# A change to a kernel

A Trainium2 kernel in Tile. Each change is traced through the code before it is run; then its result is given, and at the end why.

## The inputs

From the reference program:

~~~python
D_MODEL = 2048
BATCH = 1
SEQ = 256
DEPTH = 2
CONV_DIM = 512
CONV_K = 3
MLA_HEADS = 8
QK_NOPE = 128
QK_ROPE = 64
QK_HEAD = QK_NOPE + QK_ROPE
V_DIM = 128
MLA_DIM = MLA_HEADS * V_DIM
Q_LORA = 512
KV_LORA = 256
ROPE_THETA = 10000.0
Q_BLOCK = 128
RWKV_HEADS = 8
RWKV_N = 64
RWKV_DIM = RWKV_HEADS * RWKV_N
DECAY_LORA = 64
A_LORA = 64
RWKV_SHIFT_SIZES = (RWKV_DIM, DECAY_LORA, RWKV_DIM, RWKV_DIM, A_LORA)
RWKV_SHIFT_DIM = 3 * RWKV_DIM + DECAY_LORA + A_LORA
RWKV_GN_EPS = 64e-5
MIX_DIM = CONV_DIM + MLA_DIM + RWKV_DIM
IN_SIZES = (CONV_DIM, CONV_DIM, CONV_DIM, CONV_DIM,
            Q_LORA, KV_LORA, QK_ROPE, MLA_DIM,
            RWKV_SHIFT_DIM, RWKV_DIM)
IN_TOTAL = sum(IN_SIZES)
LN_EPS = 1e-5
RMS_EPS = 1e-6
DEEPNORM_ALPHA = (2 * DEPTH) ** 0.25
DEEPNORM_BETA = (8 * DEPTH) ** -0.25
kernel_name = "hybrid_conv_mla_rwkv7_deepnorm"
_drawn_inputs = setup_inputs
def setup_inputs(seed: int = 0) -> dict:
    key = jax.random.key(seed)
    ks = jax.random.split(key, 24)
    n = lambda i, shape: jax.random.normal(ks[i], shape, jnp.float32)
    L = DEPTH
    x = n(0, (BATCH, SEQ, D_MODEL))
    positions = (jnp.arange(SEQ, dtype=jnp.int32)[None, :]
                 + jax.random.randint(ks[1], (BATCH, 1), 0, 4096, dtype=jnp.int32))
    return {
        "x": x,
        "positions": positions,
        "w_in": n(2, (L, D_MODEL, IN_TOTAL)) * D_MODEL ** -0.5,
        "conv_w": n(3, (L, CONV_K, CONV_DIM)) * CONV_K ** -0.5,
        "q_norm_g": 1.0 + 0.02 * n(4, (L, Q_LORA)),
        "w_uq": n(5, (L, Q_LORA, MLA_HEADS * QK_HEAD)) * Q_LORA ** -0.5,
        "kv_norm_g": 1.0 + 0.02 * n(6, (L, KV_LORA)),
        "w_ukv": n(7, (L, KV_LORA, MLA_HEADS * (QK_NOPE + V_DIM))) * KV_LORA ** -0.5,
        "rwkv_mu": jax.random.uniform(ks[8], (L, RWKV_SHIFT_DIM), jnp.float32),
        "rwkv_w0": 0.3 * n(9, (L, RWKV_DIM)),
        "rwkv_w2": n(10, (L, DECAY_LORA, RWKV_DIM)) * 0.5 * DECAY_LORA ** -0.5,
        "rwkv_a0": 0.3 * n(11, (L, RWKV_DIM)),
        "rwkv_a2": n(12, (L, A_LORA, RWKV_DIM)) * 0.5 * A_LORA ** -0.5,
        "rwkv_k_k": 0.85 + 0.05 * n(13, (L, RWKV_DIM)),
        "rwkv_k_a": 1.0 + 0.05 * n(14, (L, RWKV_DIM)),
        "rwkv_r_k": 0.1 * n(15, (L, RWKV_HEADS, RWKV_N)),
        "rwkv_gn_g": 1.0 + 0.02 * n(16, (L, RWKV_DIM)),
        "rwkv_gn_b": 0.02 * n(17, (L, RWKV_DIM)),
        "w_out": n(18, (L, MIX_DIM, D_MODEL)) * MIX_DIM ** -0.5 * DEEPNORM_BETA,
        "ln_g": 1.0 + 0.02 * n(19, (L, D_MODEL)),
        "ln_b": 0.02 * n(20, (L, D_MODEL)),
    }
def setup_inputs(seed=0):
    import zlib
    import numpy as np
    out = dict(_drawn_inputs(seed))
    spreads = {}
    factors = {'q_norm_g': 8.0,
     'kv_norm_g': 8.0,
     'rwkv_w0': 3.236,
     'rwkv_w2': 5.567,
     'rwkv_k_k': 8.0,
     'rwkv_k_a': 6.001,
     'rwkv_gn_g': 8.0,
     'rwkv_gn_b': 8.0}
    for name, (base, spread) in spreads.items():
        noise = np.random.default_rng([zlib.crc32(name.encode()), seed]).standard_normal(out[name].shape)
        drawn = base * np.exp(spread * noise) if base else spread * noise
        out[name] = __import__('jax').numpy.asarray(drawn.astype(out[name].dtype))
    for name, factor in factors.items():
        out[name] = (out[name] * factor).astype(out[name].dtype)
    return out
~~~

## The kernel

This version passes the check below. Parts that the changes do not touch are left out, as marked.

~~~python
import math
from contextlib import ExitStack
import numpy as np
import concourse.bass as bass
import concourse.tile as tile
from concourse import mybir
from concourse._compat import with_exitstack
F32 = mybir.dt.float32
F32R = mybir.dt.float32r
I32 = mybir.dt.int32
AF = mybir.ActivationFunctionType
ALU = mybir.AluOpType
AX = mybir.AxisListType
P = 128
D = 2048
S = 256
L = 2
NKC = D // P
N4 = 6
NC4 = 5
AHEAD = 1500
N8 = 9
HEADS = 8
ALPHA = float((2 * L) ** 0.25)
SCALE = float(192.0 ** -0.5)
KAPPA = float(math.exp(-0.5))
LN_EPS = 1e-5
RMS_EPS = 1e-6
GN_EPS = 64e-5
C_CB, C_CC, C_CH, C_CG = 0, 512, 1024, 1536
C_CQ, C_CKV, C_KPE, C_MG = 2048, 2560, 2816, 2880
C_R = 3904
C_WD = C_R + 512
C_K = C_WD + 64
C_V = C_K + 512
C_AD = C_V + 512
C_RG = C_AD + 64
Q_CONV, Q_QG, Q_KVG, Q_MUR, Q_MUWA, Q_MUK, Q_MUV = 0, 12, 16, 18, 22, 23, 27
Q_W0, Q_A0, Q_KK, Q_KA, Q_RK, Q_GNG, Q_GNB, Q_LNG, Q_LNB = 31, 35, 39, 43, 47, 51, 55, 59, 75
NQ = 91
K_ID, K_BONE, K_ONE, K_GM, K_CM, K_IF, K_SG, K_W = 0, 128, 256, 384, 512, 896, 897, 898
GROUPS = ["k", "r", "a", "v", "cc", "ch", "cb", "cg", "cq", "rg", "mg0", "mg1"]
COLS = {
# ... lines 44 to 48 left out
def constants():
    c = np.zeros((P, K_W), np.float32)
    i = np.arange(P)
    c[:, K_ID:K_ID + P] = np.eye(P)
    c[:, K_BONE:K_BONE + P] = (i[:, None] // 64) == (i[None, :] // 64)
    c[:, K_ONE:K_ONE + P] = 1.0
    s, t = i[:, None] % 64, np.arange(64)[None, :]
    c[:, K_GM:K_GM + 64] = s < t
    c[:, K_GM + 64:K_GM + 128] = s <= t
    caus = np.where(i[None, :] <= i[:, None], 0.0, -1e30)
    c[:, K_CM:K_CM + 128] = caus
    c[:, K_CM + 256:K_CM + 384] = caus
# ... lines 61 to 63 left out
    e = np.broadcast_to(np.eye(32, dtype=np.float32).reshape(1, 1024), (64, 1024))
    return c, e
def lay_out(inp):
    inp = {k: np.asarray(v) for k, v in inp.items()}
    idx = np.concatenate([np.arange(c, c + w) for g in GROUPS for c, w in COLS[g]])
    w = inp["w_in"][:, :, idx].reshape(L, NKC, P, len(GROUPS), 512)
    o = {"x": inp["x"], "positions": inp["positions"]}
    o["xT"] = inp["x"][0].T.reshape(NKC, P, S).transpose(1, 0, 2)
    o["w_in"] = w.transpose(0, 3, 2, 1, 4)
    o["w_out"] = inp["w_out"].reshape(L, NKC, P, 4, 512).transpose(0, 3, 2, 1, 4)
    q = inp["w_uq"].reshape(L, 4, P, 4, 2, 192)
# ... lines 75 to 81 left out
    o["par"] = np.concatenate([r.reshape(L, -1, P) for r in rows], 1).transpose(2, 0, 1)
    o["wa"] = np.concatenate([inp["rwkv_w2"], inp["rwkv_a2"]], 1)
    o["gb"] = np.stack([inp["ln_g"], inp["ln_b"]], 1)
    o["cst"], o["eye32"] = constants()
    return {k: np.ascontiguousarray(v) for k, v in o.items()}
@with_exitstack
def hybrid_layers(ctx: ExitStack, tc: tile.TileContext, x, positions, xT, w_in, w_out, w_uq, w_ukv, par, wa_in, gb_in,
                  cst, eye32, out, taps=None, depth=L):
    nc = tc.nc
    taps = taps or {}
    PSUM = bass.MemoryType.PSUM
    cp = ctx.enter_context(tc.tile_pool(name="cp", bufs=1))
    pp = ctx.enter_context(tc.tile_pool(name="pp", bufs=4, space=PSUM))
    pm = ctx.enter_context(tc.tile_pool(name="pm", bufs=4, space=PSUM))
    wr = ctx.enter_context(tc.tile_pool(name="wr", bufs=3))
    wh = ctx.enter_context(tc.tile_pool(name="wh", bufs=4))
    sl = ctx.enter_context(tc.tile_pool(name="sl", bufs=1))
    sm = ctx.enter_context(tc.tile_pool(name="sm", bufs=2))
    dr = ctx.enter_context(tc.tile_pool(name="dr", bufs=1, space=bass.MemoryType.DRAM))
    V, A, G, T = nc.vector, nc.scalar, nc.gpsimd, nc.tensor
    def tap(name, ap):
        if name in taps:
            nc.sync.dma_start(taps[name], ap)
    def after(inst, earlier):
        tc.add_manual_dep(inst.ins, earlier.ins.name,
                          mybir.DependencyInfo(mybir.DependencyClass.NoSync, mybir.DependencyReason.DATA),
                          reason="loads no earlier than needed")
    cs = cp.tile([P, K_W], F32, tag="cs", name="cs")
    first_cs = nc.gpsimd.dma_start(cs, cst)
    ident = cs[:, K_ID:K_ID + P]
    bones = cs[:, K_BONE:K_BONE + P]
    ones = cs[:, K_ONE:K_ONE + P]
    gmask = cs[:, K_GM:K_GM + P]
    def slot(tag, name, shape=(P, 4, S), bufs=1, dt=F32):
        return sl.tile(list(shape), dt, tag=tag, name=name, bufs=bufs)
    def s4(name, shape=(P, 4, S)):
        return slot("s4", name, shape, N4)
    def c4(name, shape=(P, 4, S), dt=F32):
        return slot("c4", name, shape, NC4, dt)
    def s8(name, shape=(P, 8, S), dt=F32):
        return slot("s8", name, shape, N8, dt)
    def pair(name):
        return s8(name, (P, 2, 4, S), F32R)
    hl = lambda tiles, kc: (tiles[kc // 4][:, 0, kc % 4, :], tiles[kc // 4][:, 1, kc % 4, :])
    hl2 = lambda tiles, kc: (tiles[kc // 4][:, 0, kc % 4:kc % 4 + 2, :], tiles[kc // 4][:, 1, kc % 4:kc % 4 + 2, :])
    def split_in(hi, lo, src):
        A.copy(hi, src)
        V.tensor_tensor(lo, src, hi.bitcast(F32), ALU.subtract)
    xres = x
    xs = [pair(f"x0_{g}") for g in range(4)]
    def load_x(k0, n):
        xt = c4(f"xt0_{k0}", (P, n, S))
        nc.sync.dma_start(xt, xT[:, k0:k0 + n, :])
        with tc.high_priority():
            for j in range(0, n, 2):
                m = min(2, n)
                t, at = xs[(k0 + j) // 4], (k0 + j) % 4
                split_in(t[:, 0, at:at + m, :], t[:, 1, at:at + m, :], xt[:, j:j + m, :])
    pars = cp.tile([P, L, NQ], F32, tag="pars", name="pars")
    first_par = nc.gpsimd.dma_start(pars, par)
    def load_params(l):
        pq = pars[:, l, :]
        pc = cp.tile([P, 29], F32, tag=f"pc{l}", name=f"pc{l}")
        V.tensor_scalar(pc[:, 0:13], pq[:, Q_MUR:Q_MUR + 13], -1.0, 1.0, ALU.mult, ALU.add)
        V.tensor_scalar(pc[:, 13:21], pq[:, Q_W0:Q_W0 + 8], 0.5, None, ALU.mult)
        V.tensor_scalar(pc[:, 21:25], pq[:, Q_KA:Q_KA + 4], 0.5, None, ALU.mult)
        V.tensor_scalar(pc[:, 25:29], pq[:, Q_KA:Q_KA + 4], -0.5, 1.0, ALU.mult, ALU.add)
        col = lambda j: pq[:, j:j + 1] if j < NQ else pc[:, j - NQ:j - NQ + 1]
        return dict(col=col, om=NQ - Q_MUR, hw=NQ + 13, ha=NQ + 17, hk=NQ + 21, ok=NQ + 25)
    posi = sm.tile([P, S], I32, tag="rs", name="posi", bufs=2)
    first_pos = nc.gpsimd.dma_start(posi, positions[0:1, :].to_broadcast([P, S]))
    cosT = cp.tile([P, S], F32, tag="cosT", name="cosT")
    sinT = cp.tile([P, S], F32, tag="sinT", name="sinT")
    def rope_tables():
        ang = sm.tile([P, S], F32, tag="rt", name="ang")
        nn = sm.tile([P, S], F32, tag="rt", name="nn")
        V.tensor_copy(ang, posi)
        V.tensor_scalar(ang, ang, cs[:, K_IF:K_IF + 1], None, ALU.mult)
        magic = 12582912.0
        V.tensor_scalar(nn, ang, float(np.float32(1.0 / (2 * math.pi))), magic, ALU.mult, ALU.add)
        V.tensor_scalar(nn, nn, magic, None, ALU.subtract)
        c1 = 6.28125
        c2 = float(np.float32(np.round((2 * math.pi - c1) * 2 ** 20) / 2 ** 20))
        c3 = float(np.float32(2 * math.pi - c1 - c2))
        for c in (c1, c2, c3):
            V.scalar_tensor_tensor(ang, nn, -c, ang, ALU.mult, ALU.add)
        lim = 3.1415925
        V.tensor_scalar(ang, ang, lim, -lim, ALU.min, ALU.max)
        A.activation(sinT, ang, AF.Sin, scale=cs[:, K_SG:K_SG + 1])
        V.scalar_tensor_tensor(nn, ang, -1.0, ang, ALU.mult, ALU.min)
        V.tensor_scalar(nn, nn, math.pi / 2, None, ALU.add)
        A.activation(cosT, nn, AF.Sin)
    running, done = [], set()
    def run(gen):
        running.append(gen)
    def tick(n=1):
        for _ in range(n):
            for g in list(running):
                if next(g, "end") == "end":
                    running.remove(g)
    def until(name):
        while name not in done:
            yield
    def finish(name):
        while name not in done:
            assert running
            tick()
    def split_w(raw, name):
        nk, n = raw.shape[1:]
        k = 1024 // n if n == 256 else 2
        hi = wh.tile([P, k, 1024 // k], F32R, tag="hi", name=f"hi_{name}")
        lo = wh.tile([P, k, 1024 // k], F32R, tag="lo", name=f"lo_{name}")
        with tc.high_priority(AHEAD):
            A.copy(hi[:, 0:nk, 0:n], raw)
            V.tensor_tensor(lo[:, 0:nk, 0:n], raw, hi[:, 0:nk, 0:n].bitcast(F32), ALU.subtract)
        return hi, lo
    def rsqrt(dst, src, scale, ep, shape, name):
        v = sm.tile([P] + shape, F32, tag="nv", name=f"nv_{name}", bufs=1)
        w = sm.tile([P] + shape, F32, tag="rt", name=f"nw_{name}")
        V.tensor_scalar(v, src, scale, ep, ALU.mult, ALU.add)
        A.activation(dst, v, AF.Sqrt)
        V.reciprocal(dst, dst)
        V.tensor_tensor(w, dst, dst, ALU.mult)
        V.scalar_tensor_tensor(w, w, -0.5, v, ALU.mult, ALU.mult)
        V.scalar_tensor_tensor(dst, w, 1.5, dst, ALU.add, ALU.mult)
    def inv_root(dst, v, shape, name):
        w = sm.tile([P] + shape, F32, tag="nr", name=f"nr_{name}")
        V.tensor_scalar(dst.bitcast(I32), v.bitcast(I32), -0.5, float(0x5F3759DF), ALU.mult, ALU.add)
        for _ in range(3):
            V.tensor_tensor(w, dst, dst, ALU.mult)
            V.scalar_tensor_tensor(w, w, -0.5, v, ALU.mult, ALU.mult)
            V.scalar_tensor_tensor(dst, w, 1.5, dst, ALU.add, ALU.mult)
    def mm3(o, lh, ll, rh, rl, first, last):
        m = T.matmul(o, lh, rh, start=first, stop=False, skip_group_check=True)
        T.matmul(o, lh, rl, start=False, stop=False, skip_group_check=True)
        T.matmul(o, ll, rh, start=False, stop=last, skip_group_check=True)
        return m
    def weights(src, n, k0, nk, name):
        raw = wr.tile([P, 4, n] if n < 512 else [P, 4, 512], F32, tag="raw", name=f"w_{name}")
        nc.sync.dma_start(raw[:, 0:nk], src[:, k0:k0 + nk, :])
        d = 4 if n == 256 else 2
        return [(k0 + k, split_w(raw[:, k:min(k + d, nk)], f"{name}_{k}")) for k in range(0, nk, d)]
    def in_group(l, xs, name):
        ps = [pp.tile([P, 2, S], F32, tag="acc", name=f"u_{name}{l}_{i}") for i in range(2)]
        first = l == 0 and name == GROUPS[0]
        steps = [(0, 1), (1, 1), (2, 2)] + [(k, 4) for k in (4, 8, 12)] if first else [(k, 4) for k in (0, 4, 8, 12)]
        for k0, step in steps:
            if first:
                load_x(k0, step)
            for k2, (hi, lo) in weights(w_in[l, GROUPS.index(name)], 512, k0, step, f"{name}{l}_{k0}"):
                for kc in range(k2, min(k2 + 2, k0 + step)):
                    k = kc - k2
                    for b in range(4):
                        m = mm3(ps[b // 2][:, b % 2, :], hi[:, k, b * P:(b + 1) * P], lo[:, k, b * P:(b + 1) * P],
                            *hl(xs, kc), kc == 0 and b % 2 == 0, kc == NKC - 1)
                        if first and kc == 2 and b == 0:
                            for d in (first_cs, first_par, first_pos):
                                after(d, m)
                if not (first and k0 < 2):
                    tick()
        return [ps[0][:, 0, :], ps[0][:, 1, :], ps[1][:, 0, :], ps[1][:, 1, :]], ps
    def gate(ps2, name):
        th = sm.tile([P, 2, S], F32, tag="b2", name=f"th_{name}", bufs=3)
        with tc.high_priority(AHEAD):
            A.activation(th, ps2, AF.Tanh, scale=0.5)
        sg = sm.tile([P, 2, S], F32, tag="b2", name=f"sg_{name}", bufs=3)
        with tc.high_priority(AHEAD):
            V.scalar_tensor_tensor(sg, th, 1.0, ps2, ALU.add, ALU.mult)
        return sg
    UNITS = [(h, c) for c in range(4) for h in range(HEADS)]
    def shift_mix(pq, dst, u, mcol):
        col = pq["col"]
        with tc.high_priority(AHEAD):
            A.activation(dst, u, AF.Identity, scale=col(mcol + pq["om"]))
            V.scalar_tensor_tensor(dst[:, 1:S], u[:, 0:S - 1], col(mcol), dst[:, 1:S], ALU.mult, ALU.add)
    chunks = lambda a: a.rearrange("p (c t) -> p c t", t=64)
    halves = [slice(0, 64), slice(64, 128)]
    def rwkv(l, pq, u, t):
        yield from until(f"k{l}")
        yield from rwkv_k(l, pq, t, u["k"][0])
        yield from until(f"r{l}")
        yield from rwkv_r(l, pq, t, u["r"][0])
        yield from until(f"a{l}")
        yield from rwkv_decay(l, pq, t, u["a"][0][0])
        yield from rwkv_scale(l, pq, t)
        yield from rwkv_products(l, t)
        inv = rwkv_inverse(l, t)
        while f"v{l}" not in done:
            next(inv)
            yield
        yield from rwkv_v(l, pq, t, u["v"][0])
        fill = rwkv_pairs(l, t)
        while True:
            a, b = next(inv, "end"), next(fill, "end")
            if a == b == "end":
                break
            yield
        yield from rwkv_chain(l, t)
        done.add(f"chain{l}")
        yield from rwkv_norm(l, pq, t)
        yield from until(f"rg{l}")
        yield from rwkv_gate(l, t, u["rg"][1])
    def rwkv_k(l, pq, st, uk):
        col = pq["col"]
        kx, ksq, kkn, rn = s4(f"kx{l}"), s4(f"ksq{l}"), s4(f"kkn{l}"), s4(f"rn{l}")
        for b in range(4):
            shift_mix(pq, kx[:, b, :], uk[b], Q_MUK + b)
            if b % 2:
                yield
        for b in range(4):
            A.activation(kkn[:, b, :], kx[:, b, :], AF.Identity, scale=col(Q_KK + b))
            A.activation(ksq[:, b, :], kkn[:, b, :], AF.Square)
            if b % 2:
                yield
        for b2 in range(2):
            pn = pm.tile([P, 2, S], F32, tag="m", name=f"pn{l}_{b2}")
            T.matmul(pn, bones, ksq[:, 2 * b2:2 * b2 + 2, :], start=True, stop=True)
            V.tensor_scalar(rn[:, 2 * b2:2 * b2 + 2, :], pn, 1e-24, None, ALU.max)
        yield
        A.activation(rn, rn, AF.Sqrt)
        V.reciprocal(rn, rn)
        yield
        V.tensor_tensor(kkn, kkn, rn, ALU.mult)
        st.update(kx=kx, kkn=kkn)
    def rwkv_r(l, pq, st, ur):
        rx = s4(f"rx{l}")
        for b in range(4):
            shift_mix(pq, rx[:, b, :], ur[b], Q_MUR + b)
            if b % 2:
                yield
        st["rx"] = rx
    def rwkv_decay(l, pq, st, us):
        col = pq["col"]
        wa = sm.tile([P, 512], F32, tag="b2", name=f"wa{l}", bufs=3)
        nc.scalar.dma_start(wa, wa_in[l])
        wa_x = sm.tile([P, S], F32, tag="rs", name=f"wax{l}", bufs=2)
        shift_mix(pq, wa_x, us, Q_MUWA)
        A.activation(wa_x[0:64, :], wa_x[0:64, :], AF.Tanh)
        cuma = s8(f"cuma{l}", (P, 4, 4, 96))
        cumb = s8(f"cumb{l}", (P, 4, 4, 96))
        V.memset(cuma[:, :, :, 0:32], 0.0)
        V.memset(cumb[:, :, :, 0:32], 0.0)
        tha = s4(f"tha{l}")
        yield
        for b in range(4):
            pw = pm.tile([P, S], F32, tag="m", name=f"pw{l}_{b}")
            T.matmul(pw, wa[0:64, b * P:(b + 1) * P], wa_x[0:64, :], start=True, stop=True)
            A.activation(cuma[:, b, :, 32:96], pw.rearrange("p (c t) -> p c t", c=4), AF.Tanh,
                         scale=0.5, bias=col(pq["hw"] + b))
            pa = pm.tile([P, S], F32, tag="m", name=f"pa{l}_{b}")
            T.matmul(pa, wa[64:128, b * P:(b + 1) * P], wa_x[64:128, :], start=True, stop=True)
            A.activation(tha[:, b, :], pa, AF.Tanh, scale=0.5, bias=col(pq["ha"] + b))
            if b % 2:
                yield
        ca = cuma.rearrange("p b c t -> p (b c) t")
        cb = cumb.rearrange("p b c t -> p (b c) t")
        V.tensor_scalar(ca[:, :, 32:96], ca[:, :, 32:96], 0.5, 0.5, ALU.mult, ALU.add)
        for d in (1, 2, 4, 8, 16, 32):
            V.tensor_tensor(cb[:, :, 32:96], ca[:, :, 32:96], ca[:, :, 32 - d:96 - d], ALU.add)
            ca, cb = cb, ca
            yield
        pe = slot("pe", f"pe{l}", (P, 16, 65))
        V.memset(pe[:, :, 0:1], 1.0)
        A.activation(pe[:, :, 1:65], ca[:, :, 32:96], AF.Exp, scale=-KAPPA)
        pinv = s4(f"pinv{l}")
        A.activation(pinv.rearrange("p b (c t) -> p (b c) t", t=64), ca[:, :, 32:96], AF.Exp, scale=KAPPA)
        st.update(pe=pe, pinv=pinv, tha=tha)
        yield
    def rwkv_scale(l, pq, st):
        col = pq["col"]
        kx, kkn, rx, tha, pe, pinv = (st[k] for k in ("kx", "kkn", "rx", "tha", "pe", "pinv"))
        kp = s4(f"kp{l}")
        for b in range(4):
            A.activation(kp[:, b, :], tha[:, b, :], AF.Identity, scale=col(pq["hk"] + b), bias=col(pq["ok"] + b))
# ... lines 356 to 378 left out
    def rwkv_v(l, pq, st, uv):
        rx = st["rx"]
        vx = s4(f"vx{l}")
        for b in range(4):
            shift_mix(pq, vx[:, b, :], uv[b], Q_MUV + b)
            if b % 2:
                yield
        bon = s4(f"bon{l}")
        for b2 in range(2):
            pb = pm.tile([P, 2, S], F32, tag="m", name=f"pb{l}_{b2}")
            T.matmul(pb, bones, rx[:, 2 * b2:2 * b2 + 2, :], start=True, stop=True)
            V.tensor_tensor(bon[:, 2 * b2:2 * b2 + 2, :], pb, vx[:, 2 * b2:2 * b2 + 2, :], ALU.mult)
            yield
        st["bon"], st["vx"] = bon, vx
    def rwkv_products(l, st):
        ar, bk = st["ar"], st["bk"]
        gs = [s8(f"gs{l}_{i}", (P, 2, HEADS, P)) for i in range(2)]
        for c in range(4):
            cc = slice(c * 64, (c + 1) * 64)
            for par in range(2):
                r = halves[par]
                pg = pm.tile([P, 4, P], F32, tag="m", name=f"pg{l}_{c}_{par}")
                for b in range(4):
                    T.matmul(pg[:, b, :].rearrange("p (q t) -> p q t", q=2), bk[r, b * 4 + c, :], ar[r, b, :, cc],
                             start=True, stop=True)
                gv = gs[c // 2][:, c % 2].rearrange("p (b q) t -> p b q t", q=2)[:, :, par, :]
                st["mark"] = V.tensor_tensor(gv, pg, gmask.unsqueeze(1).to_broadcast([P, 4, P]), ALU.mult)
            yield
        st["gs"] = gs
        col, rx, kp = params[l]["col"], st["rx"], st["kp"]
        for b in range(4):
            V.scalar_tensor_tensor(rx[:, b, :], rx[:, b, :], col(Q_RK + b), kp[:, b, :], ALU.mult, ALU.mult)
    def rwkv_inverse(l, st):
        gs = st["gs"]
        bd = dr.tile([64, 32, 32], F32, tag=f"bd{l}", name=f"bd{l}")
        for par in range(2):
            for k in range(2):
                r = slice(par * 64 + k * 32, par * 64 + k * 32 + 32)
                u0 = (par * 2 + k) * 16
                for i in range(2):
                    src = gs[i].rearrange("p c (b q) t -> p c b q t", q=2)[r, :, :, par, k * 32:k * 32 + 32]
                    nc.sync.dma_start(bd[u0 + 8 * i:u0 + 8 * i + 8].rearrange("(c b) i j -> i c b j", b=4), src)
        bt = s4(f"bt{l}", (64, 32, 32))
        nc.sync.dma_start(bt, bd)
        xi = s4(f"xi{l}", (64, 32, 32))
        after(nc.sync.dma_start(xi, eye32.rearrange("p (i j) -> p i j", j=32)), st["mark"])
        yield
        yield
        yield
        n = 0
        for j in range(31, 0, -1):
            w = 32 - j
            tm = sm.tile([64, j, w], F32, tag="rt", name=f"tm{l}_{j}")
            V.tensor_tensor(tm, bt[:, 0:j, j:j + 1].to_broadcast([64, j, w]),
                            xi[:, j:j + 1, j:32].to_broadcast([64, j, w]), ALU.mult)
            V.tensor_tensor(xi[:, 0:j, j:32], xi[:, 0:j, j:32], tm, ALU.add)
            n += 1
# ... lines 436 to 438 left out
        xd = dr.tile([64, 32, 32], F32, tag=f"xd{l}", name=f"xd{l}")
        nc.sync.dma_start(xd, xi)
        xq = s4(f"xq{l}", (P, 4, 4, 64))
        xt1 = sm.tile([P, 4, 4, 32], F32, tag="s", name=f"xt1{l}")
        V.memset(xq, 0.0)
        yield
        for par in range(2):
            for k in range(2):
                r = slice(par * 64 + k * 32, par * 64 + k * 32 + 32)
                u0 = (par * 2 + k) * 16
                nc.sync.dma_start(xq[r, :, :, k * 32:k * 32 + 32],
                                    xd[u0:u0 + 16].rearrange("(c b) i j -> i c b j", b=4))
        yield
        yield
        for par in range(2):
# ... lines 454 to 456 left out
        zs = sm.tile([P, 16, 32], F32, tag="pts", name=f"zs{l}")
        for par in range(2):
            a0_, b0_ = par * 64, par * 64 + 32
            pz = pm.tile([P, 16, 32], F32, tag="m", name=f"pz{l}_{par}")
            for c in range(4):
                for b in range(4):
                    T.matmul(pz[b0_:b0_ + 32, c * 4 + b, :], gs[c // 2][a0_:a0_ + 32, c % 2, 2 * b + par, 32:64],
                             xt1[a0_:a0_ + 32, c, b, :], start=True, stop=True)
            V.tensor_copy(zs[b0_:b0_ + 32], pz[b0_:b0_ + 32])
        yield
        for par in range(2):
            a0_, b0_ = par * 64, par * 64 + 32
            px = pm.tile([P, 16, 32], F32, tag="m", name=f"px{l}_{par}")
            for c in range(4):
                for b in range(4):
                    T.matmul(px[a0_:a0_ + 32, c * 4 + b, :], zs[b0_:b0_ + 32, c * 4 + b, :],
                             xq[b0_:b0_ + 32, c, b, 32:64], start=True, stop=True)
            V.tensor_copy(xq[a0_:a0_ + 32, :, :, 32:64].rearrange("p c b t -> p (c b) t"), px[a0_:a0_ + 32])
        yield
        st["xq"] = xq
    def rwkv_pairs(l, st):
# ... lines 478 to 480 left out
        for b2 in range(2):
            for par in range(2):
                r = halves[par]
                pk = pm.tile([P, 2, 4, 64], F32, tag="m", name=f"pk{l}_{b2}_{par}")
                for bb in range(2):
                    for c in range(4):
                        T.transpose(pk[:, bb, c, :], bk[r, (b2 * 2 + bb) * 4 + c, :], ident[r, r])
                for bb in range(2):
                    A.copy(hv(bkt, slice(0, 128), b2 * 2 + bb, par), pk[:, bb])
            yield
        uvt = s8(f"uvt{l}", (P, 4, HEADS, 64))
        for b2 in range(2):
            for par in range(2):
                r, o = halves[par], halves[1 - par]
                pv = pm.tile([P, 2, 4, 64], F32, tag="m", name=f"pv{l}_{b2}_{par}")
                for bb in range(2):
                    for c in range(4):
                        T.matmul(pv[o, bb, c, :], vx[r, b2 * 2 + bb, c * 64:(c + 1) * 64], ident[r, r],
                                 start=True, stop=True)
                for bb in range(2):
# ... lines 501 to 504 left out
        for c2 in range(2):
            pq_ = pm.tile([P, 2, 4, 64], F32, tag="m", name=f"pq{l}_{c2}")
# ... lines 507 to 517 left out
    def rwkv_chain(l, st):
        gs, xq, uvt, bkt, qs, ar, pe = (st[k] for k in ("gs", "xq", "uvt", "bkt", "qs", "ar", "pe"))
        y = s4(f"y{l}", (P, 2, HEADS, 64))
        rs = halves
        state = None
        def out(c, state):
            cc = slice(c * 64, (c + 1) * 64)
            yr = halves[c % 2]
            for par in range(2):
                py = pm.tile([P, 4, 64], F32, tag="m", name=f"py{l}_{c}_{par}")
                for b in range(4):
                    h = 2 * b + par
                    T.matmul(py[yr, b, :], gs[c // 2][:, c % 2, h, 64:128], uvt[:, c, h, :], start=True, stop=state is None)
                    if state is not None:
                        T.matmul(py[yr, b, :], ar[rs[par], b, 1, cc], state[rs[par], b, :], start=False, stop=True)
                A.copy(y[:, c // 2].rearrange("p (b q) t -> p b q t", q=2)[yr, :, par, :], py[yr])
        for c in range(4):
# ... lines 535 to 537 left out
            else:
                pr_ = pm.tile([P, 4, 64], F32, tag="m", name=f"prh{l}_{c}")
# ... lines 540 to 545 left out
            pu = pm.tile([P, 4, 64], F32, tag="m", name=f"pu{l}_{c}")
# ... lines 547 to 556 left out
            if c < 3:
                pst = pm.tile([P, 4, 64], F32, tag="m", name=f"pst{l}_{c}")
# ... lines 559 to 576 left out
    def rwkv_norm(l, pq, st):
# ... lines 578 to 580 left out
        mean = sm.tile([P, 16], F32, tag="gm", name=f"gm{l}")
# ... lines 582 to 587 left out
        var = sm.tile([P, 16], F32, tag="gv", name=f"gv{l}")
        V.tensor_reduce(var, sq, AX.X, ALU.add)
        rs_ = sm.tile([P, 16], F32, tag="grs", name=f"grs{l}", bufs=1)
# ... lines 591 to 596 left out
        for b2 in range(2):
            pt = pm.tile([P, 2, S], F32, tag="m", name=f"pt{l}_{b2}")
# ... lines 599 to 610 left out
    def rwkv_gate(l, st, urg):
        yy = st["yy"]
        st["mr"] = pair(f"mr{l}")
        for b2 in range(2):
            bs = slice(b2 * 2, b2 * 2 + 2)
            sg = gate(urg[b2], f"rg{l}_{b2}")
            V.scalar_tensor_tensor(yy[:, bs, :], sg, 0.5, yy[:, bs, :], ALU.mult, ALU.mult)
            split_in(*hl2([st["mr"]], b2 * 2), yy[:, bs, :])
            yield
    def latent(l, pq, u, t):
        col = pq["col"]
        yield from until(f"a{l}")
        t["kpe"] = slot("kpe", f"kpe{l}", (P, S))
        with tc.high_priority(AHEAD):
            rope(t["kpe"], u["a"][0][1], f"k{l}")
        kv = squares(l, "kv", [u["a"][1][1]], 2)
        yield from until(f"cq{l}")
        q = squares(l, "q", u["cq"][1], 4)
        yield
        t["hl"] = yield from rms(l, "kv", *kv, 2, Q_KVG, col)
        t["hlq"] = yield from rms(l, "q", *q, 4, Q_QG, col)
        done.update((f"kvn{l}", f"qn{l}"))
        yield from until(f"uq{l}")
        yield from mla_attend(l, t)
        for half in range(2):
            yield from until(f"mg{half}{l}")
            yield from mla_gate(l, t, half, u[f"mg{half}"][1])
        done.add(f"ma{l}")
    def squares(l, name, us, nb):
        c = c4(f"c{name}{l}", (P, nb, S))
        sqs = []
        with tc.high_priority(AHEAD):
            for i, u in enumerate(us):
                sq = sm.tile([P, 2, S], F32, tag="b2", name=f"s{name}{l}_{i}", bufs=3)
# ... lines 645 to 649 left out
        rs_ = sm.tile([P, S], F32, tag="rs", name=f"sum{name}{l}", bufs=2)
        V.tensor_tensor(rs_, sqs[0][:, 0, :], sqs[0][:, 1, :], ALU.add)
        return c, rs_
    def rms(l, name, c, rs_, nb, gcol, col):
        pr_ = pm.tile([P, S], F32, tag="m", name=f"prs{name}{l}")
        T.matmul(pr_, ones, rs_, start=True, stop=True)
# ... lines 656 to 669 left out
    def rope(dst, ps, name):
        tmp = sm.tile([P, S], F32, tag="rt", name=f"rt_{name}")
        V.tensor_tensor(dst, ps, cosT, ALU.mult)
        for q in range(4):
            o = slice(q * 32, q * 32 + 32)
            i = slice((q ^ 1) * 32, (q ^ 1) * 32 + 32)
            V.tensor_tensor(tmp[o, :], ps[i, :], sinT[o, :], ALU.mult)
        V.tensor_tensor(dst, dst, tmp, ALU.add)
    def mla_kv(l, st):
        hi, lo = st["hl"]
        kn = s8(f"kn{l}", (P, HEADS, S))
        vt = s8(f"vt{l}", (P, 2, HEADS, P))
        for h2 in range(4):
            (_, (whi, wlo)), = weights(w_ukv[l, h2], 512, 0, 2, f"ukv{l}_{h2}")
            pk = pp.tile([P, 2, S], F32, tag="acc", name=f"pkn{l}_{h2}")
            pv = pp.tile([P, 2, S], F32, tag="acc", name=f"pvt{l}_{h2}")
# ... lines 686 to 700 left out
    def mla_q(l, st):
        hi, lo = st["hlq"]
        qn = s8(f"qn{l}", (P, HEADS, S))
        qp = c4(f"qp{l}")
        for g in range(4):
            raws = [hl_ for _, hl_ in weights(w_uq[l, g], 384, 0, 4, f"uq{l}_{g}")]
            pn = pp.tile([P, 2, S], F32, tag="acc", name=f"pqn{l}_{g}")
            pe_ = pp.tile([P, S], F32, tag="acc", name=f"pqp{l}_{g}")
# ... lines 709 to 720 left out
    def mla_attend(l, st):
# ... lines 722 to 724 left out
        def scores(h):
            r = halves[h % 2]
            ps = pm.tile([P, 384], F32, tag="m", name=f"sc{l}_{h}")
            for q0, k1, o in ((0, 128, slice(0, 128)), (128, 256, slice(128, 384))):
                T.matmul(ps[:, o], qn[:, h, q0:q0 + P], kn[:, h, 0:k1], start=True, stop=False)
                T.matmul(ps[:, o], qp[r, h // 2, q0:q0 + P], kpe[r, 0:k1], start=False, stop=True)
            s = sm.tile([P, 384], F32, tag="s", name=f"s{l}_{h}")
            mx = sm.tile([P, 6], F32, tag="mx", name=f"mx{l}_{h}")
            for i, o in both:
                V.tensor_tensor_reduce(s[:, o], ps[:, o], cs[:, K_CM + o.start:K_CM + o.stop], 1.0, -3.0e38,
                                       ALU.add, ALU.max, mx[:, i:i + 1])
            V.tensor_scalar(mx[:, 2:4], mx[:, 0:2], -SCALE, None, ALU.mult)
            for i, o in both:
                A.activation(s[:, o], s[:, o], AF.Exp, scale=SCALE, bias=mx[:, 2 + i:3 + i],
                             accum_out=mx[:, 4 + i:5 + i])
            V.reciprocal(mx[:, 4:6], mx[:, 4:6])
            for i, o in both:
                V.tensor_scalar(s[:, o], s[:, o], mx[:, 4 + i:5 + i], None, ALU.mult)
            live[h] = s
        def turn(h):
            s = live[h]
            pt = pm.tile([P, 3, P], F32, tag="m", name=f"ptr{l}_{h}")
            for i in range(3):
                T.transpose(pt[:, i, :], s[:, i * P:i * P + P], ident)
            pts = sm.tile([P, 3, P], F32, tag="pts", name=f"pts{l}_{h}")
            A.copy(pts, pt)
            live[h] = pts
        def values(h):
            pts = live.pop(h)
            po = pm.tile([P, S], F32, tag="m", name=f"po{l}_{h}")
            T.matmul(po[:, P:S], vt[:, 1, h, :], pts[:, 2, :], start=True, stop=False, skip_group_check=True)
            T.matmul(po, vt[:, 0, h, :], pts[:, 0:2, :], start=False, stop=True, skip_group_check=True)
            A.copy(qn[:, h, :], po)
        for h in range(HEADS + 3):
# ... lines 759 to 766 left out
    def mla_gate(l, st, half, umg):
        ot = st["ot"]
        m = st[f"ma{half}"] = pair(f"ma{l}_{half}")
        for i in range(2):
            sg = gate(umg[i], f"mg{l}_{half}_{i}")
            h0 = half * 4 + i * 2
            y = ot[:, h0:h0 + 2, :]
            st["mark"] = V.scalar_tensor_tensor(y, sg, 0.5, y, ALU.mult, ALU.mult)
            split_in(*hl2([m], i * 2), y)
            yield
    def conv(l, pq, u, t):
        col = pq["col"]
        yield from until(f"cc{l}")
        x = c4(f"cu{l}")
        with tc.high_priority(AHEAD):
            for i in range(2):
                A.copy(x[:, 2 * i:2 * i + 2, :], u["cc"][1][i])
        yield from until(f"ch{l}")
        with tc.high_priority(AHEAD):
            for i in range(2):
                V.tensor_tensor(x[:, 2 * i:2 * i + 2, :], u["ch"][1][i], x[:, 2 * i:2 * i + 2, :], ALU.mult)
        yield
        y = c4(f"cy{l}")
        for b in range(4):
            A.activation(y[:, b, :], x[:, b, :], AF.Identity, scale=col(Q_CONV + 8 + b))
            for d in (1, 2):
                V.scalar_tensor_tensor(y[:, b, d:S], x[:, b, 0:S - d], col(Q_CONV + 8 - 4 * d + b), y[:, b, d:S],
                                       ALU.mult, ALU.add)
            if b % 2:
                yield
        yield from until(f"cb{l}")
        with tc.high_priority(AHEAD):
            for i in range(2):
                V.tensor_tensor(y[:, 2 * i:2 * i + 2, :], u["cb"][1][i], y[:, 2 * i:2 * i + 2, :], ALU.mult)
        yield from until(f"cg{l}")
        for i in range(2):
            sg = gate(u["cg"][1][i], f"cg{l}_{i}")
            v = y[:, 2 * i:2 * i + 2, :]
            V.scalar_tensor_tensor(v, sg, 0.5, v, ALU.mult, ALU.mult)
            yield
        yield from until(f"chain{l}")
        m = t["mc"] = pair(f"mc{l}")
        for i in range(2):
            split_in(*hl2([m], 2 * i), y[:, 2 * i:2 * i + 2, :])
            yield
    def out_proj(l, ms, xres, last, mark):
        zs, gbs = [], []
        stats = sm.tile([P, 2, 5, 6], F32, tag="bst", name=f"bst{l}")
        mv = sm.tile([P, 2, 2], F32, tag="mv", name=f"mv{l}")
        rstd = sm.tile([P, 2], F32, tag="rstd", name=f"rstd{l}")
        xs = None if last else [pair(f"x{l + 1}_{g}") for g in range(4)]
        xn = out if last else dr.tile([1, S, D], F32, tag=f"x{l}", name=f"xres{l}")
        col = params[l]["col"]
        def add(po, g, at, n, h, i):
            z = zs[g][:, h, at:at + n]
            V.scalar_tensor_tensor(z, z, ALPHA, po, ALU.mult, ALU.add)
            V.bn_stats(stats[:, h, i, :], z)
        def rows(g):
            return xn[0, :, g * 512:(g + 1) * 512].rearrange("(h p) c -> p h c", p=P)
        def norm(h):
            with tc.high_priority(2 * AHEAD):
                V.bn_aggr(mv[:, h, :], stats[:, h].rearrange("p g s -> p (g s)"))
                V.tensor_scalar(mv[:, h, 1:2], mv[:, h, 1:2], LN_EPS, None, ALU.add)
                inv_root(rstd[:, h:h + 1], mv[:, h, 1:2], [1], f"ln{l}_{h}")
                for g in range(4):
                    z = zs[g][:, h, :]
                    if last:
                        V.scalar_tensor_tensor(z, z, mv[:, h, 0:1], gbs[g][:, 0, :], ALU.subtract, ALU.mult)
                        V.scalar_tensor_tensor(z, z, rstd[:, h:h + 1], gbs[g][:, 1, :], ALU.mult, ALU.add)
                        (nc.sync if g % 2 else nc.scalar).dma_start(rows(g)[:, h], z)
                        continue
                    V.tensor_scalar(z, z, mv[:, h, 0:1], rstd[:, h:h + 1], ALU.subtract, ALU.mult)
                    for j0, nj in ([(0, 2), (2, 2)] if g == 0 else [(0, 4)]):
                        pt = pm.tile([P, nj, P], F32, tag="m", name=f"xt{l}_{h}_{g}_{j0}")
                        xf = sm.tile([P, nj, P], F32, tag="b2", name=f"xf{l}_{h}_{g}_{j0}", bufs=3)
                        for j in range(nj):
                            T.transpose(pt[:, j, :], z[:, (j0 + j) * P:(j0 + j + 1) * P], ident)
                        for j in range(nj):
                            kc = g * 4 + j0 + j
                            A.activation(xf[:, j, :], pt[:, j, :], AF.Identity, scale=col(Q_LNG + kc), bias=col(Q_LNB + kc))
                        hi, lo = (xs[g][:, i, j0:j0 + nj, h * P:(h + 1) * P] for i in range(2))
                        V.tensor_copy(hi, xf)
                        V.tensor_tensor(lo, xf, hi.bitcast(F32), ALU.subtract)
        order = [0, 12, 4, 8]
        for g in range(4):
            xr = c4(f"xr{l}_{g}", (P, 2, 512))
            after(nc.scalar.dma_start(xr, xres[0, :, g * 512:(g + 1) * 512].rearrange("(h p) c -> p h c", p=P)), mark)
            zs.append(xr)
            gb = s4(f"gb{l}_{g}", (P, 2, 512))
            after(nc.scalar.dma_start(gb, gb_in[l:l + 1, :, g * 512:(g + 1) * 512].to_broadcast([P, 2, 512])), mark)
            gbs.append(gb)
            for at, n in ([(0, 512)] if g < 3 else [(0, 256), (256, 256)]):
                split = at > 0
                po = [pp.tile([P, n], F32, tag="acc", name=f"po{l}_{g}_{at}_{h}") for h in range(2)]
                ws = []
                for k0 in order:
                    ws += weights(w_out[l, g][:, :, at:at + n], n, k0, 4, f"wo{l}_{g}_{at}_{k0}")
                    if split:
                        continue
                    for k2, (whi, wlo) in ws:
                        for kc in range(k2, k2 + whi.shape[1]):
                            mh, ml = hl(ms, kc)
                            for h in range(2):
                                t = slice(h * P, h * P + P)
                                mm3(po[h], mh[:, t], ml[:, t], whi[:, kc - k2, 0:n], wlo[:, kc - k2, 0:n],
                                    kc == order[0], kc == order[-1] + 3)
                    ws = []
                for h in range(2):
                    if split:
                        t = slice(h * P, h * P + P)
                        for k2, (whi, wlo) in ws:
                            for kc in range(k2, k2 + whi.shape[1]):
                                mh, ml = hl(ms, kc)
                                mm3(po[h], mh[:, t], ml[:, t], whi[:, kc - k2, 0:n], wlo[:, kc - k2, 0:n],
                                    kc == order[0], kc == order[-1] + 3)
                    add(po[h], g, at, n, h, g + (at > 0))
                    if split:
                        norm(h)
        if not last:
            for g in range(4):
                for h in range(2):
                    G.tensor_tensor(zs[g][:, h, :], zs[g][:, h, :], gbs[g][:, 0, :], ALU.mult)
                    G.tensor_tensor(zs[g][:, h, :], zs[g][:, h, :], gbs[g][:, 1, :], ALU.add)
                nc.gpsimd.dma_start(rows(g), zs[g])
        return xn, xs
    if taps.get("free"):
        print("free SBUF", tile.free_sbuf_bytes_per_partition(tc))
    params = []
    for l in range(depth):
        u, t = {}, {}
        def grp(name):
            u[name] = in_group(l, xs, name)
            done.add(f"{name}{l}")
            tick()
        if l == 0:
            pars_loaded = True
        params.append(load_params(l))
        run(rwkv(l, params[l], u, t))
        run(latent(l, params[l], u, t))
        run(conv(l, params[l], u, t))
        for name in ("k", "r", "a", "v", "cq", "cc", "ch", "cb", "cg"):
            grp(name)
            if l == 0 and name == "k":
                rope_tables()
        finish(f"kvn{l}")
        mla_kv(l, t)
        finish(f"qn{l}")
        mla_q(l, t)
        done.add(f"uq{l}")
        for name in ("rg", "mg0", "mg1"):
            grp(name)
        finish(f"ma{l}")
        xres, xs = out_proj(l, [t["mc"], t["ma0"], t["ma1"], t["mr"]], xres, l == depth - 1, t["mark"])
_INS = ["x", "positions", "xT", "w_in", "w_out", "w_uq", "w_ukv", "par", "wa", "gb", "cst", "eye32"]
def kernel(**inputs):
    import concourse.bacc as bacc
    from concourse.bass_utils import run_bass_kernel_spmd
    nc = bacc.Bacc("TRN2", target_bir_lowering=False, num_devices=1)
    arrays, args = {}, []
    laid = lay_out(inputs)
    for name in _INS:
        a = laid[name]
        arrays[f"in_{name}_dram"] = a
        args.append(nc.dram_tensor(f"in_{name}_dram", a.shape, mybir.dt.from_np(a.dtype), kind="ExternalInput").ap())
    args.append(nc.dram_tensor("out_0_dram", (1, S, D), F32, kind="ExternalOutput").ap())
    with tile.TileContext(nc, schedule_with_timeline_sim=True) as tc:
        hybrid_layers(tc, *args)
    r = run_bass_kernel_spmd(nc, [arrays], core_ids=[0])
    return r.results[0]["out_0_dram"]
~~~

## The check

Each version is built for the chip and then run in the instruction-level simulator with its race detector on. The run must end, and the outputs must be finite and agree with the reference within bounds. A version can fail by a data race, a semaphore race, a deadlock, NaN or inf, wrong values, a read of memory that it has not written, or a refusal by the build. The simulator fills memory that was never written with NaN and refuses most reads of bytes that still belong to an earlier tile. Tile gives a tile its slot at its first write; tiles of one tag take their slots in the order in which the code first writes them, while other ready work may be reordered; a deadlock over slots is found when the kernel is built.

## Change 1, to the kernel above

~~~diff
--- before.py
+++ after.py
@@ -19,6 +19,7 @@
 N4 = 6
 NC4 = 5
 AHEAD = 1500
+WARM = 8
 N8 = 9
 HEADS = 8
 ALPHA = float((2 * L) ** 0.25)
@@ -107,15 +108,21 @@
                           mybir.DependencyInfo(mybir.DependencyClass.NoSync, mybir.DependencyReason.DATA),
                           reason="loads no earlier than needed")
     cs = cp.tile([P, K_W], F32, tag="cs", name="cs")
-    first_cs = nc.gpsimd.dma_start(cs, cst)
     ident = cs[:, K_ID:K_ID + P]
     bones = cs[:, K_BONE:K_BONE + P]
     ones = cs[:, K_ONE:K_ONE + P]
     gmask = cs[:, K_GM:K_GM + P]
+    pars = cp.tile([P, L, NQ], F32, tag="pars", name="pars")
+    posi = sm.tile([P, S], I32, tag="rs", name="posi", bufs=2)
+    def load_constants(x):
+        G.tensor_copy(pars[0:1, 0, 0:1], x[0:1, 0:1])
+        nc.gpsimd.dma_start(pars, par)
+        nc.gpsimd.dma_start(cs, cst)
+        nc.gpsimd.dma_start(posi, positions[0:1, :].to_broadcast([P, S]))
     def slot(tag, name, shape=(P, 4, S), bufs=1, dt=F32):
         return sl.tile(list(shape), dt, tag=tag, name=name, bufs=bufs)
-    def s4(name, shape=(P, 4, S)):
-        return slot("s4", name, shape, N4)
+    def s4(name, shape=(P, 4, S), dt=F32):
+        return slot("s4", name, shape, N4, dt)
     def c4(name, shape=(P, 4, S), dt=F32):
         return slot("c4", name, shape, NC4, dt)
     def s8(name, shape=(P, 8, S), dt=F32):
@@ -129,16 +136,25 @@
         V.tensor_tensor(lo, src, hi.bitcast(F32), ALU.subtract)
     xres = x
     xs = [pair(f"x0_{g}") for g in range(4)]
+    STEPS = [(0, 1), (1, 1), (2, 2), (4, 2), (6, 2), (8, 4), (12, 4)]
     def load_x(k0, n):
         xt = c4(f"xt0_{k0}", (P, n, S))
-        nc.sync.dma_start(xt, xT[:, k0:k0 + n, :])
+        (nc.gpsimd if k0 else nc.sync).dma_start(xt, xT[:, k0:k0 + n, :])
         with tc.high_priority():
             for j in range(0, n, 2):
                 m = min(2, n)
                 t, at = xs[(k0 + j) // 4], (k0 + j) % 4
                 split_in(t[:, 0, at:at + m, :], t[:, 1, at:at + m, :], xt[:, j:j + m, :])
-    pars = cp.tile([P, L, NQ], F32, tag="pars", name="pars")
-    first_par = nc.gpsimd.dma_start(pars, par)
+        if k0 == 8:
+            load_constants(xt[:, 0, :])
+    def warm_up():
+        z = s4("zero", (P, 512))
+        V.memset(z, 0.0)
+        zr = s4("zeror", (P, 512), F32R)
+        V.tensor_copy(zr, z)
+        pz = pm.tile([P, 512], F32, tag="m", name="pzero")
+        for i in range(WARM):
+            T.matmul(pz, zr[:, 0:P], zr, start=True, stop=True)
     def load_params(l):
         pq = pars[:, l, :]
         pc = cp.tile([P, 29], F32, tag=f"pc{l}", name=f"pc{l}")
@@ -148,8 +164,6 @@
         V.tensor_scalar(pc[:, 25:29], pq[:, Q_KA:Q_KA + 4], -0.5, 1.0, ALU.mult, ALU.add)
         col = lambda j: pq[:, j:j + 1] if j < NQ else pc[:, j - NQ:j - NQ + 1]
         return dict(col=col, om=NQ - Q_MUR, hw=NQ + 13, ha=NQ + 17, hk=NQ + 21, ok=NQ + 25)
-    posi = sm.tile([P, S], I32, tag="rs", name="posi", bufs=2)
-    first_pos = nc.gpsimd.dma_start(posi, positions[0:1, :].to_broadcast([P, S]))
     cosT = cp.tile([P, S], F32, tag="cosT", name="cosT")
     sinT = cp.tile([P, S], F32, tag="sinT", name="sinT")
     def rope_tables():
@@ -199,8 +213,7 @@
         v = sm.tile([P] + shape, F32, tag="nv", name=f"nv_{name}", bufs=1)
         w = sm.tile([P] + shape, F32, tag="rt", name=f"nw_{name}")
         V.tensor_scalar(v, src, scale, ep, ALU.mult, ALU.add)
-        A.activation(dst, v, AF.Sqrt)
-        V.reciprocal(dst, dst)
+        A.activation(dst, v, AF.Abs_reciprocal_sqrt)
         V.tensor_tensor(w, dst, dst, ALU.mult)
         V.scalar_tensor_tensor(w, w, -0.5, v, ALU.mult, ALU.mult)
         V.scalar_tensor_tensor(dst, w, 1.5, dst, ALU.add, ALU.mult)
@@ -212,31 +225,31 @@
             V.scalar_tensor_tensor(w, w, -0.5, v, ALU.mult, ALU.mult)
             V.scalar_tensor_tensor(dst, w, 1.5, dst, ALU.add, ALU.mult)
     def mm3(o, lh, ll, rh, rl, first, last):
-        m = T.matmul(o, lh, rh, start=first, stop=False, skip_group_check=True)
+        T.matmul(o, lh, rh, start=first, stop=False, skip_group_check=True)
         T.matmul(o, lh, rl, start=False, stop=False, skip_group_check=True)
         T.matmul(o, ll, rh, start=False, stop=last, skip_group_check=True)
-        return m
-    def weights(src, n, k0, nk, name):
-        raw = wr.tile([P, 4, n] if n < 512 else [P, 4, 512], F32, tag="raw", name=f"w_{name}")
+    def weights(src, n, k0, nk, name, raw=None):
+        if raw is None:
+            raw = wr.tile([P, 4, n] if n < 512 else [P, 4, 512], F32, tag="raw", name=f"w_{name}")
         nc.sync.dma_start(raw[:, 0:nk], src[:, k0:k0 + nk, :])
         d = 4 if n == 256 else 2
         return [(k0 + k, split_w(raw[:, k:min(k + d, nk)], f"{name}_{k}")) for k in range(0, nk, d)]
     def in_group(l, xs, name):
         ps = [pp.tile([P, 2, S], F32, tag="acc", name=f"u_{name}{l}_{i}") for i in range(2)]
         first = l == 0 and name == GROUPS[0]
-        steps = [(0, 1), (1, 1), (2, 2)] + [(k, 4) for k in (4, 8, 12)] if first else [(k, 4) for k in (0, 4, 8, 12)]
-        for k0, step in steps:
+        if first:
+            warm_up()
+        for k0, step in STEPS if first else [(k, 4) for k in (0, 4, 8, 12)]:
+            raw = None
             if first:
                 load_x(k0, step)
-            for k2, (hi, lo) in weights(w_in[l, GROUPS.index(name)], 512, k0, step, f"{name}{l}_{k0}"):
+                raw = s4(f"w_first{k0}", (P, step, 512)) if step < 4 else None
+            for k2, (hi, lo) in weights(w_in[l, GROUPS.index(name)], 512, k0, step, f"{name}{l}_{k0}", raw):
                 for kc in range(k2, min(k2 + 2, k0 + step)):
                     k = kc - k2
                     for b in range(4):
-                        m = mm3(ps[b // 2][:, b % 2, :], hi[:, k, b * P:(b + 1) * P], lo[:, k, b * P:(b + 1) * P],
+                        mm3(ps[b // 2][:, b % 2, :], hi[:, k, b * P:(b + 1) * P], lo[:, k, b * P:(b + 1) * P],
                             *hl(xs, kc), kc == 0 and b % 2 == 0, kc == NKC - 1)
-                        if first and kc == 2 and b == 0:
-                            for d in (first_cs, first_par, first_pos):
-                                after(d, m)
                 if not (first and k0 < 2):
                     tick()
         return [ps[0][:, 0, :], ps[0][:, 1, :], ps[1][:, 0, :], ps[1][:, 1, :]], ps
@@ -296,11 +309,13 @@
         for b2 in range(2):
             pn = pm.tile([P, 2, S], F32, tag="m", name=f"pn{l}_{b2}")
             T.matmul(pn, bones, ksq[:, 2 * b2:2 * b2 + 2, :], start=True, stop=True)
-            V.tensor_scalar(rn[:, 2 * b2:2 * b2 + 2, :], pn, 1e-24, None, ALU.max)
-        yield
-        A.activation(rn, rn, AF.Sqrt)
-        V.reciprocal(rn, rn)
-        yield
+            V.tensor_scalar(ksq[:, 2 * b2:2 * b2 + 2, :], pn, 1e-24, None, ALU.max)
+        yield
+        A.activation(rn, ksq, AF.Abs_reciprocal_sqrt)
+        V.tensor_tensor(ksq, ksq, rn, ALU.mult)
+        V.scalar_tensor_tensor(ksq, ksq, -0.5, rn, ALU.mult, ALU.mult)
+        yield
+        V.scalar_tensor_tensor(rn, ksq, 1.5, rn, ALU.add, ALU.mult)
         V.tensor_tensor(kkn, kkn, rn, ALU.mult)
         st.update(kx=kx, kkn=kkn)
     def rwkv_r(l, pq, st, ur):
@@ -313,7 +328,7 @@
     def rwkv_decay(l, pq, st, us):
         col = pq["col"]
         wa = sm.tile([P, 512], F32, tag="b2", name=f"wa{l}", bufs=3)
-        nc.scalar.dma_start(wa, wa_in[l])
+        nc.gpsimd.dma_start(wa, wa_in[l])
         wa_x = sm.tile([P, S], F32, tag="rs", name=f"wax{l}", bufs=2)
         shift_mix(pq, wa_x, us, Q_MUWA)
         A.activation(wa_x[0:64, :], wa_x[0:64, :], AF.Tanh)
~~~

### Trace

1. The diff, in order.
 - `WARM = 8`: a loop count.
 - The `first_cs` load leaves the top. `pars` and `posi` tiles move up, and their loads and that of `cs` go into a new `load_constants(x)`, which first runs `G.tensor_copy(pars[0:1, 0, 0:1], x[0:1, 0:1])`.
 - `s4` gains `dt`.
 - `STEPS` has seven entries; `load_x` uses the GpSimd queue when `k0` is nonzero, and at `k0 == 8` calls `load_constants(xt[:, 0, :])`.
 - `warm_up` adds two `s4` tiles, one `pm` tile of tag "m", and eight matmuls.
 - The old `pars` and `posi` tiles and loads are deleted.
 - `rsqrt` and `rwkv_k` use `AF.Abs_reciprocal_sqrt`.
 - `mm3` returns nothing; `weights` takes an optional `raw`; `in_group` warms up, uses `STEPS`, puts short weight loads in `s4`, and drops the three `after` edges.
 - `wa` is loaded from the GpSimd queue.

2. Weight slots in `s4`, six buffers of 4 KiB per partition. First writes in code order: zero, zeror, w_first0, w_first1, w_first2, w_first4, then w_first6. The first six fill the slots. Does the seventh block? It takes the slot of `zero`, whose last reader is `V.tensor_copy(zr, z)`, which depends only on the memset. `kx0` then takes the slot of `zeror`, freed after eight matmuls, and later tiles take those of the weight tiles, freed by `split_w`. The tag advances.

3. Shapes of the short loads. Step 1: `raw` is [P, 1, 512], `raw[:, 0:1]` is 2 KiB, and `split_w` fills `hi[:, 0:1, 0:512]`. Middle trip, `k0 = 4`, step 2: [P, 2, 512] is 4 KiB, one split, `kc` 4 and 5. Last trip, `k0 = 12`, step 4: `raw` stays None and the `wr` tile is used, with splits at 12 and 14. The steps sum to 1+1+2+2+2+4+4 = 16 = `NKC`, so `kc == NKC - 1` is reached and every chunk is multiplied once. For `k0 = 6`, step 2, `(k0 + j) // 4` is 1 and `at` is 2, inside the pair. Coverage closes.

4. `c4` holds five slots; the x chunks are 0, 1, 2, 4, 6, 8, 12. Chunk 8 takes the slot of chunk 0, freed by `split_in`; chunk 12 takes that of chunk 1. Neither release depends on a later GpSimd load, so the in-order GpSimd queue is not held by itself. The copy inside `load_constants` reads chunk 8 after its DMA, an SBUF to SBUF copy of one fp32 on partition 0, legal on GpSimd.

5. Warm-up operands. `zr` is written whole, [P, 512] as float32r, before the matmuls read it; the stationary slice is 128 columns, and the output is 512 fp32 columns, 2 KiB, one bank as the Trainium skill's PSUM page requires. Each trip has `start=True`, and nobody reads `pz`. The shared buffer "m" is released after the last write.

6. Arithmetic of the new root. In `rwkv_k`, with v the clamped sum in `ksq` and r the estimate in `rn`: `ksq` becomes v·r, then -0.5·v·r², then `rn` becomes (1.5 - 0.5·v·r²)·r. That is one Newton step, and `ksq` as the destination of the clamp comes after both matmuls that read it, or on disjoint column pairs. In `rsqrt`, the same step follows the estimate. The Trainium skill does not say how accurate this activation function is.

7. Moved writers: who writes `pars` before its first read? The only writes left are in `load_constants`: the one-element copy, then `nc.gpsimd.dma_start(pars, par)`. That function runs only from `load_x` under `if k0 == 8`, which runs only from `in_group` when `first` is true, that is inside `grp("k")` at layer 0.

8. Now the main loop, which the diff does not change. At l = 0 it runs `params.append(load_params(l))`, then three `run` calls, which only append generators, and then `for name in ("k", ...): grp(name)`. So `load_params(0)` is issued before the first `load_x`. Its first statement is `V.tensor_scalar(pc[:, 0:13], pq[:, Q_MUR:Q_MUR + 13], ...)` with `pq = pars[:, 0, :]`, reading 13 columns from column 18 on all 128 partitions. Three more read columns 31 to 38 and 43 to 46.

9. Does any dependency put these reads after the load? Tile derives dependencies from the order in which instructions are issued, so a read issued before a write is at most ordered ahead of that write, never after it. Before the change, `first_par = nc.gpsimd.dma_start(pars, par)` stood in the function body and was issued ahead of the loop; it was the only earlier writer and is now deleted. `pars_loaded = True` is a Python name that nothing uses. Even the copy of one element, at column 0 of partition 0, lies later and covers none of those columns. Hence four reads of a tile with no bytes written, and no slot yet since a slot comes with the first write.

10. The other moved tiles. `cs` is first read through `bones` in `rwkv_k`, after `until("k0")`, and `posi` in `rope_tables()`, called after `grp("k")`; during that group the ticks leave all three generators in their `until`. Both reads follow `load_constants`. `col` on raw `pars` columns is likewise used after it, but `pc0` columns come from the four early reads and would feed `shift_mix` as `scale`.

11. Other places. `wa` from the GpSimd queue writes a tile of tag "b2" that Tile guards, and its matmul reads it after. The dropped `after` edges only delayed loads. The partly omitted functions are not needed.

12. Weighing. Steps 2 to 6 and 10 show no failure. The reads of `pars` in `load_params(0)` ahead of its load occur on every schedule, because the program itself issues them in that order. The expected first failure is a read of a tile that was never written; NaN in `pc0` would only be its consequence if it went further.

Verdict before the run: it reads memory that it has not written, or goes out of bounds (chance of passing: 3 in 100).

### Result

The version read memory that it had not written, or went out of bounds.

~~~text
RuntimeError: Attempt to read data for sbuf tensor pars_79 (id: 7) accessed memory that's uninitialized
~~~

## Trying a fix

Steps 8 and 9 found this. The message's `pars_79` is the tile `pars`, uninitialized when `load_params(0)` reads it. The repair must issue those four reads after `load_constants` yet before `rwkv_k`; deferring them past group "k" keeps the late load.

~~~diff
--- before.py
+++ after.py
@@ -159,10 +159,11 @@
         pq = pars[:, l, :]
         pc = cp.tile([P, 29], F32, tag=f"pc{l}", name=f"pc{l}")
-        V.tensor_scalar(pc[:, 0:13], pq[:, Q_MUR:Q_MUR + 13], -1.0, 1.0, ALU.mult, ALU.add)
-        V.tensor_scalar(pc[:, 13:21], pq[:, Q_W0:Q_W0 + 8], 0.5, None, ALU.mult)
-        V.tensor_scalar(pc[:, 21:25], pq[:, Q_KA:Q_KA + 4], 0.5, None, ALU.mult)
-        V.tensor_scalar(pc[:, 25:29], pq[:, Q_KA:Q_KA + 4], -0.5, 1.0, ALU.mult, ALU.add)
+        def derive():
+            V.tensor_scalar(pc[:, 0:13], pq[:, Q_MUR:Q_MUR + 13], -1.0, 1.0, ALU.mult, ALU.add)
+            V.tensor_scalar(pc[:, 13:21], pq[:, Q_W0:Q_W0 + 8], 0.5, None, ALU.mult)
+            V.tensor_scalar(pc[:, 21:25], pq[:, Q_KA:Q_KA + 4], 0.5, None, ALU.mult)
+            V.tensor_scalar(pc[:, 25:29], pq[:, Q_KA:Q_KA + 4], -0.5, 1.0, ALU.mult, ALU.add)
         col = lambda j: pq[:, j:j + 1] if j < NQ else pc[:, j - NQ:j - NQ + 1]
-        return dict(col=col, om=NQ - Q_MUR, hw=NQ + 13, ha=NQ + 17, hk=NQ + 21, ok=NQ + 25)
+        return dict(col=col, derive=derive, om=NQ - Q_MUR, hw=NQ + 13, ha=NQ + 17, hk=NQ + 21, ok=NQ + 25)
     cosT = cp.tile([P, S], F32, tag="cosT", name="cosT")
     sinT = cp.tile([P, S], F32, tag="sinT", name="sinT")
@@ -912,4 +913,6 @@
         def grp(name):
             u[name] = in_group(l, xs, name)
+            if name == "k":
+                params[l]["derive"]()
             done.add(f"{name}{l}")
             tick()
~~~

The four reads now follow the load issued at `k0 == 8`, and come before `done.add` and the tick that lets `rwkv_k` use `pc0`. The generators keep their tick order, and no tile or byte is added. What remains is what the fault hid in the simulator, among it the accuracy of `Abs_reciprocal_sqrt` after one Newton step, and the data in the seven new tiles in the `s4` tag. The trace found no failure in these, so a pass is likely. Chance of passing: 84 in 100.

The patched version passed the check.

The run confirms that the reads of `pars` now follow its load, and that the faults the forecast feared did not show; it tested no hunk of the change alone, and the patched version was not run on a chip. The patch cures the fault and keeps the whole change. The text before the patch asked too much in saying that all four reads must come before `rwkv_k`: of the columns of `pc0`, `rwkv_k` uses only ones that the first of the four operations fills. Layer 1, whose `pars` data was already loaded, has its four operations deferred too. The unused `pars_loaded = True` remains and could go.

## Why change 1 failed

The deciding rule is that Tile takes dependencies from issue order, so a load issued after a read cannot supply it. It comes from the language's access tracking. Before the change, the load in the function body stood ahead of the main loop and protected these reads.

On a chip (not run) nothing would stop the read: `pc0` would take stale SBUF bytes and feed `shift_mix` as its scale, giving wrong values.

The trace in hindsight. Steps 7 to 9 reached the real cause, and step 9 decided it.

Step 10 has two false statements. "`cs` is first read through `bones`": in issue order the first read is `cs[:, K_IF:K_IF + 1]` in `rope_tables()`, since `rwkv_k` has by then issued only its first two `shift_mix` calls. "the ticks leave all three generators in their `until`": `grp` calls `done.add` and then `tick()`, which takes `rwkv` past it. Both reads of `cs` still follow `load_constants`, so the conclusion stands. That tick also sets the limit for a repair that leaves the three `run` calls ahead of `grp("k")`: the first of the four operations, which fills columns 0 to 12 of `pc0`, has to be issued before it, since the two `shift_mix` calls read those columns. The other three only have to come before `rwkv_decay` and `rwkv_scale` read theirs; the patched version issues all four before the tick.

The patched version keeps every hunk of the change and adds only the deferred `derive()` in `load_params` and its call in `grp`, so steps 2 to 6 were right to find no failure in the simulator. The finding did not rest on left-out lines.

To carry over. When a load moves into a helper called later, list every read of its tile in issue order, including setup functions such as `load_params` in an unchanged main loop, and check that each comes after the load.
